# A change to a kernel

A Trainium2 kernel in Tile. Each change is traced through the code before it is run; then its result is given, and at the end why.

## The inputs

From the reference program:

~~~python
D_MODEL = 1024
BATCH = 1
SEQ = 2048
DEPTH = 1
MIX_WIDTH = D_MODEL
FOURIER_WIDTH = MIX_WIDTH // 2
FOURIER_GROUPS = 8
FOURIER_GROUP_DIM = FOURIER_WIDTH // FOURIER_GROUPS
HYENA_WIDTH = MIX_WIDTH - FOURIER_WIDTH
HYENA_ORDER = 2
SHORT_CONV = 3
POS_BANDS = 16
POS_EMB_DIM = 1 + 2 * POS_BANDS
FILTER_HIDDEN = 64
FILTER_INNER_LAYERS = 2
N_DIRECTIONS = 2
IN_WIDTH = FOURIER_WIDTH + (HYENA_ORDER + 1) * HYENA_WIDTH
D_FF = 4 * D_MODEL
DECAY_TARGET = 1e-2
FAST_DECAY_PCT = 0.3
SLOW_DECAY_PCT = 1.5
MAX_DECAY = math.log(DECAY_TARGET) / FAST_DECAY_PCT
MIN_DECAY = math.log(DECAY_TARGET) / SLOW_DECAY_PCT
EPS = 1e-5
kernel_name = 'hybrid_fnet_hyena_parallel_block'
_drawn_inputs = setup_inputs
def setup_inputs(seed: int = 0) -> dict:
    key = jax.random.key(seed)
    ks = jax.random.split(key, 20)
    f32 = jnp.float32
    def nrm(k, shape, scale):
        return jax.random.normal(k, shape, f32) * scale
    def gain(k, shape):
        return 1.0 + 0.02 * jax.random.normal(k, shape, f32)
    return {
        'x': jax.random.normal(ks[0], (BATCH, SEQ, D_MODEL), f32),
        'g_mix': gain(ks[1], (DEPTH, D_MODEL)),
        'w_in': nrm(ks[2], (DEPTH, D_MODEL, IN_WIDTH), D_MODEL ** -0.5),
        'conv_w': nrm(ks[3], (DEPTH, SHORT_CONV, (HYENA_ORDER + 1) * HYENA_WIDTH), SHORT_CONV ** -0.5),
        'conv_b': nrm(ks[4], (DEPTH, (HYENA_ORDER + 1) * HYENA_WIDTH), 0.01),
        'filt_w0': nrm(ks[5], (DEPTH, POS_EMB_DIM, FILTER_HIDDEN), POS_EMB_DIM ** -0.5),
        'filt_b0': nrm(ks[6], (DEPTH, FILTER_HIDDEN), 0.1),
        'filt_w_inner': nrm(ks[7], (DEPTH, FILTER_INNER_LAYERS, FILTER_HIDDEN, FILTER_HIDDEN), FILTER_HIDDEN ** -0.5),
        'filt_b_inner': nrm(ks[8], (DEPTH, FILTER_INNER_LAYERS, FILTER_HIDDEN), 0.1),
        'filt_freq': gain(ks[9], (DEPTH, FILTER_HIDDEN)),
        'filt_w_out': nrm(ks[10], (DEPTH, FILTER_HIDDEN, HYENA_ORDER * N_DIRECTIONS * HYENA_WIDTH), FILTER_HIDDEN ** -0.5),
        'long_d': nrm(ks[11], (DEPTH, HYENA_ORDER, HYENA_WIDTH), 0.1),
        'g_fourier': gain(ks[12], (DEPTH, FOURIER_WIDTH)),
        'g_hyena': gain(ks[13], (DEPTH, HYENA_WIDTH)),
        'w_out': nrm(ks[14], (DEPTH, MIX_WIDTH, D_MODEL), MIX_WIDTH ** -0.5),
        'g_mlp': gain(ks[15], (DEPTH, D_MODEL)),
        'w_fc1': nrm(ks[16], (DEPTH, D_MODEL, D_FF), D_MODEL ** -0.5),
        'w_fc2': nrm(ks[17], (DEPTH, D_FF, D_MODEL), D_FF ** -0.5),
        'g_final': gain(ks[18], (D_MODEL,)),
    }
def setup_inputs(seed=0):
    import zlib
    import numpy as np
    out = dict(_drawn_inputs(seed))
    spreads = {}
    factors = {'g_fourier': 5.386, 'g_hyena': 5.459, 'g_mlp': 3.789, 'g_final': 2.909}
    for name, (base, spread) in spreads.items():
        noise = np.random.default_rng([zlib.crc32(name.encode()), seed]).standard_normal(out[name].shape)
        drawn = base * np.exp(spread * noise) if base else spread * noise
        out[name] = __import__('jax').numpy.asarray(drawn.astype(out[name].dtype))
    for name, factor in factors.items():
        out[name] = (out[name] * factor).astype(out[name].dtype)
    return out
~~~

## The kernel

This version passes the check below. Parts that the changes do not touch are left out, as marked.

~~~python
import math
from contextlib import ExitStack
import numpy as np
import concourse.bass as bass
import concourse.tile as tile
from concourse import mybir
from concourse._compat import with_exitstack
F32 = mybir.dt.float32
FR = mybir.dt.float32r
BF16 = mybir.dt.bfloat16
AF = mybir.ActivationFunctionType
ALU = mybir.AluOpType
EPS = 1e-5
MAX_DECAY = math.log(1e-2) / 0.3
MIN_DECAY = math.log(1e-2) / 1.5
TAU = 2.0 * math.pi
MAGIC = 1.5 * 2.0**23
TAU_PARTS = (6.28125, 0.0019350051879882812, 3.019916e-07)
PI_IN = 3.1415925
def _tables():
    f32, f64 = np.float32, np.float64
    tau = 2.0 * np.pi
    T = {}
# ... lines 24 to 50 left out
    for sp in range(2):
# ... lines 52 to 85 left out
    FF = np.zeros((64, 2, 17, 2, 2, 64), f64)
# ... lines 87 to 91 left out
    R = np.zeros((2, 64, 128), f64)
# ... lines 93 to 102 left out
def _fourier_order():
    order = []
    for b in range(2):
        gs = range(4 * b, 4 * b + 4)
        order += [64 * g + k for g in gs for k in range(1, 32)]
        order += [64 * g + k for c in (gs[:2], gs[2:]) for k in (0, 32) for g in c]
        order += [64 * g + 64 - k for g in gs for k in range(1, 32)]
    return order
P = 128
NT = 16
ORDER = ("m1", "m2", "m6", "m5", "m7", "m3", "m4")
@with_exitstack
def hybrid_block(ctx: ExitStack, tc: tile.TileContext, A, out):
    nc = tc.nc
    DRAM, PSUM = bass.MemoryType.DRAM, bass.MemoryType.PSUM
    dram = ctx.enter_context(tc.tile_pool(name="dram", bufs=1, space=DRAM))
    def scratch(name, shape):
        return dram.tile(shape, F32, tag=name, name=name)
# ... lines 121 to 131 left out
    cpool = ctx.enter_context(tc.tile_pool(name="cpool", bufs=1))
    ps = ctx.enter_context(tc.tile_pool(name="ps", bufs=2, space=PSUM))
    small = ctx.enter_context(tc.tile_pool(name="small", bufs=8))
    def pool(name, side="left"):
        return tc.tile_pool(name=name, bufs=1, side=side, reuse_waits="tile")
    def pa(nm):
        return ps.tile([P, 512], F32, tag="a", name=nm, bufs=8)
    def load(pl, tag, shape, src, bufs=1):
        t = pl.tile(shape, F32, tag=tag, name=tag, bufs=bufs)
        nc.sync.dma_start(t, src)
        return t
    ident = load(cpool, "ident", [P, P], A["ident"])
    gmix = load(cpool, "gmix", [P, 8], A["g_mix"])
    ones = cpool.tile([P, P], F32, tag="ones", name="ones")
    nc.vector.memset(ones, 1.0)
    def split(hi, lo, src, scale=None, eng=None):
        if scale is None:
            nc.scalar.copy(hi, src)
            (eng or nc.vector).tensor_sub(lo, src, hi)
        else:
            nc.scalar.mul(hi, src, scale)
            nc.vector.scalar_tensor_tensor(out=lo, in0=src, scalar=scale, in1=hi, op0=ALU.mult, op1=ALU.subtract)
    def mm3(o, lh, ll, rh, rl, start, stop, more=False):
        nc.tensor.matmul(o, lhsT=lh, rhs=rh, start=start, stop=False, skip_group_check=more)
        nc.tensor.matmul(o, lhsT=lh, rhs=rl, start=False, stop=False, skip_group_check=more)
        nc.tensor.matmul(o, lhsT=ll, rhs=rh, start=False, stop=stop, skip_group_check=more)
    def rsqrt(v, pl, nm, keep=None):
        s, r = (pl.tile(list(v.shape), F32, tag=f"{a}_{nm}", name=f"{a}_{nm}") for a in ("sq", "rc"))
        q = pl.tile(list(v.shape), F32, tag=f"nw_{nm}{keep or ''}", name=f"nw_{nm}", bufs=keep)
# ... lines 161 to 172 left out
    def rms(src, width, junk, nm, keep=None):
        ssq = small.tile([P, 1], F32, tag="ssq", name=f"ssq_{nm}")
        nc.scalar.activation(junk, src, AF.Square, accum_out=ssq)
        v = small.tile([P, 1], F32, tag="var", name=f"v_{nm}")
        nc.vector.tensor_scalar(out=v, in0=ssq, scalar1=1.0 / width, scalar2=EPS, op0=ALU.mult, op1=ALU.add)
        return rsqrt(v, small, "s", keep)
    def transposed(src, nm):
        for b in (0, 4):
            pt = pa(f"pt_{nm}")
            for k in range(4):
                nc.tensor.transpose(pt[:, 128 * k : 128 * k + 128], src[:, 128 * (b + k) : 128 * (b + k) + 128], ident)
            yield b, pt.rearrange("p (k t) -> p k t", k=4)
    x_t = A["x"].rearrange("(p t) d -> p t d", t=NT)
    def fourier_weights(wp):
# ... lines 187 to 189 left out
        for k in range(9):
            if k < 8:
# ... lines 192 to 195 left out
                wt[k] = wp.tile([P, 4, 128], F32, tag="wt", name="wt", bufs=2)
                nc.scalar.copy(wt[k], p.rearrange("p (c d) -> p c d", c=4))
            if k:
# ... lines 199 to 201 left out
                wr = wp.tile([P, 512], F32, tag="wr", name="wr", bufs=2)
# ... lines 203 to 205 left out
    def filter_hidden(fh):
# ... lines 207 to 210 left out
        for half in range(2):
            cur = {}
            for layer in range(3):
                for q in (2 * half, 2 * half + 1):
# ... lines 215 to 218 left out
                    a = fh.tile([P, 512], F32, tag="arg", name="arg", bufs=2)
                    nc.vector.tensor_scalar(out=a, in0=p, scalar1=fb[:, layer : layer + 1], scalar2=fb[:, 3:4], op0=ALU.add, op1=ALU.mult)
                    n = fh.tile([P, 512], F32, tag="turn", name="turn")
# ... lines 222 to 226 left out
                    if layer < 2:
                        cur[q] = fh.tile([P, 512], F32, tag="hid", name="hid", bufs=2)
# ... lines 229 to 231 left out
                    emb = fh.tile([P, 8, P], F32, tag="emb", name="emb", bufs=2)
# ... lines 233 to 239 left out
    def weights_in(wp, sets, stage):
        w = {}
        for h, s in enumerate(sets):
            src = wfd if s < 0 else A["w_in"][:, (1536, 512, 1024)[s] : (1536, 512, 1024)[s] + 512]
            for k in range(8):
                hi, lo = (wp.tile([P, 512], FR, tag=f"{n}{h}{k}", name=f"{n}{h}{k}") for n in ("wh", "wl"))
                pl, tag, bufs = stage[(8 * h + k) % len(stage)]
                if tag != "xt":
                    t = pl.tile([P, 512], F32, tag=tag, name="st", bufs=bufs)
                    nc.sync.dma_start(t, src[128 * k : 128 * k + 128, :])
                elif k % 2 == 0:
                    two = pl.tile([P, 2, 512], F32, tag=tag, name="st2", bufs=bufs)
# ... lines 252 to 261 left out
    def project(ip, fx, cps, sets, uf):
# ... lines 263 to 265 left out
        def fetch(i):
            if uf is None and i < NT:
                t = order[i]
                xts[t] = fx.tile([P, 1024], F32, tag="xt", name="xt", bufs=2)
                for c in (slice(0, 512), slice(512, 1024)) if i == 0 else (slice(0, 1024),):
                    nc.sync.dma_start(xts[t][:, c], x_t[:, t, c])
        def norm(t, xt):
            junk = xt if t == 15 else ip.tile([P, 1024], BF16, tag="junk", name="junk")
            rx[t] = rms(xt, 1024, junk, "x", NT)
        def front(t):
            xh = ip.tile([P, 8, P], FR, tag="xh", name="xh", bufs=2)
            xl = ip.tile([P, 8, P], FR, tag="xl", name="xl", bufs=2)
            xc = ip.tile([P, 8, P], F32, tag="xc", name="xc", bufs=2)
# ... lines 279 to 290 left out
        def convolve(t, h, s, p, r):
            cp, cw = cps[h], cws[s]
            def term(j, tag, bufs):
                m = cp.tile([P, 512], F32, tag=f"{tag}_{h}", name=tag, bufs=bufs)
                nc.vector.scalar_tensor_tensor(out=m, in0=p, scalar=r, in1=cw[:, j, :], op0=ALU.mult, op1=ALU.mult)
                return m
            def neighbour(j, d):
                full = cp.tile([P, 512], F32, tag=f"m2_{h}", name="full")
                nc.scalar.mul(full, p, r)
                m = cp.tile([P, 512], F32, tag=f"nb{j}_{h}", name="nb")
# ... lines 301 to 309 left out
            def finish(acc, m, tt):
                nc.vector.tensor_add(acc, acc, m)
                nc.sync.dma_start(gd[s][:, tt, :], acc)
# ... lines 313 to 335 left out
        after = [[i + 1] if h == 0 and i < 15 else [] for i, h in parts]
        if uf is not None:
            after[1:3] = [], [2]
        for at, (i, h) in enumerate(parts):
# ... lines 340 to 366 left out
            if at % 2:
                yield
    def turned(dst, c, src):
        nc.vector.transpose(dst.rearrange("p c f e -> p c e f")[:, 8 * c : 8 * c + 8], src)
    def fourier(fp, uf, e1f, ffs):
        groups = [(0,)] + [(f, f + 1) for f in range(1, 17, 2)]
        G = fp.tile([P, 128, 32, 2], F32, tag="Gf", name="Gf")
# ... lines 374 to 379 left out
        def rows(i):
            n, p = len(groups[i]), pa("pf2")
            neg = fp.tile([P, 2, P], F32, tag="neg", name="neg", bufs=2)[:, 0:n]
# ... lines 383 to 398 left out
            sb = fp.tile([P, 2, 2, 62], F32, tag="sb", name="sb", bufs=2)[:, 0:n]
            nc.scalar.copy(sb, v[:, :, 132:256].rearrange("p s (c j) -> p s c j", c=2))
            row = fp.tile([P, 2, 388], F32, tag="row", name="row", bufs=2)[:, 0:n]
            def part(c, w):
                return row[:, :, c : c + 2 * w].rearrange("p s (c j) -> p s c j", c=2)
# ... lines 404 to 412 left out
    def filters(ctx, tp, fx, fp, gp, zp, zzs, norms, emb, wo, e1k, f2, dk8, tabs):
        e1h, e1l = (fp.tile([P, P], FR, tag=n, name=n) for n in ("e1h", "e1l"))
        split(e1h, e1l, e1k)
        longd = fp.tile([P, 8], F32, tag="longd", name="longd")
# ... lines 417 to 419 left out
        class Unit:
            def __init__(self, ct, n):
                self.ct, self.n = ct, n
            def generate(self, q):
                if q == 0:
                    i = units.index(self)
                    if i in (1, 4):
                        k = zp.tile([P, 2, 8, 32, 16], FR, tag="zz", name="k")
                        self.k = [k[:, j] for j in range(2)]
                    else:
                        self.k = [(sp if i in (2, 5, 7) else fp).tile([P, 8, 32, 16], FR, tag=n, name=n) for n in ("kh", "kl")]
                    self.acc = fp.tile([P, 4, 128], F32, tag="acc", name="acc", bufs=2)
# ... lines 432 to 438 left out
                for i in range(4):
                    nc.tensor.matmul(
                        p[:, 128 * i : 128 * i + 128], lhsT=emb[:, 4 * q + i, :], rhs=wo[:, self.n, 128 * self.ct : 128 * self.ct + 128], start=True, stop=True
                    )
                k4 = fp.tile([P, 4, 128], F32, tag="kt", name="kt", bufs=2)
                nc.vector.tensor_mul(k4, p.rearrange("p (l c) -> p l c", l=4), dec)
                if q == 0:
                    self.k0 = fp.tile([1, 128], F32, tag="k0", name="k0", bufs=2)
                    nc.vector.tensor_copy(self.k0, k4[0:1, 0, :])
                hi, lo = (t.rearrange("p c l j -> p l c j")[:, 4 * q : 4 * q + 4] for t in self.k)
                split(hi, lo, k4.rearrange("p l (c j) -> p l c j", c=8), None, nc.gpsimd if q % 2 and self is not units[7] else nc.vector)
                if q == 0:
                    nc.scalar.square(self.acc, k4)
                else:
                    sq = fp.tile([P, 4, 128], F32, tag="sqr", name="sqr", bufs=2)
# ... lines 454 to 458 left out
            def normalise(self):
                i = units.index(self)
                p = pa("psum_k")
                nc.tensor.matmul(p[:, 0:1], lhsT=self.acc[:, 0, :], rhs=ones[:, 0:1], start=True, stop=True)
                v = fp.tile([P, 1], F32, tag="vk", name="vk", bufs=2)
                nc.vector.tensor_scalar(out=v, in0=p[:, 0:1], scalar1=EPS, scalar2=None, op0=ALU.add)
                self.sc = rsqrt(v, fp, "k", 8)
                self.dk = fp.tile([P, 1], F32, tag="dk", name="dk", bufs=2)
                nc.vector.tensor_scalar(out=self.dk, in0=v, scalar1=self.sc, scalar2=longd[:, i : i + 1], op0=ALU.mult, op1=ALU.mult)
                if self.n:
                    both = fp.tile([P, 1], F32, tag="both", name="both", bufs=2)
                    nc.vector.tensor_scalar(out=both, in0=self.sc, scalar1=units[i - 4].sc, scalar2=None, op0=ALU.mult)
                    self.diag = fp.tile([P, 128], F32, tag="diag", name="diag")
                    nc.scalar.mul(self.diag, ident, both)
            def skip(self):
                p = pa("pdk")[0:1, 0:128]
                nc.tensor.matmul(p, lhsT=self.dk, rhs=ident, start=True, stop=False)
                nc.tensor.matmul(p, lhsT=ones[0:1, 0:1], rhs=self.k0, start=False, stop=True)
                hi, lo = (t[0:1, :, 0, :] for t in self.k)
                k0 = p.rearrange("p (c j) -> p c j", c=8)
                nc.scalar.copy(hi, k0)
                nc.vector.tensor_sub(lo, k0, hi)
                if self.n:
                    p = pa("pdiag")
                    nc.tensor.matmul(p[:, 0:128], lhsT=ones, rhs=self.diag, start=True, stop=True)
                    nc.scalar.copy(norms[:, self.ct], p[:, 0:128])
            def scale(self, q, eng):
                z = zzs[0][:, 4 * q : 4 * q + 4, 128 * self.ct : 128 * self.ct + 128]
                eng.tensor_mul(z, z, norms[:, self.ct : self.ct + 1, :].broadcast_to([P, 4, 128]))
            def stage1(self, c):
                if c == 0 and self is units[7]:
                    self.G = fp.tile([P, 64, 32, 2], F32, tag="kh", name="Gk")
                elif c == 0:
                    self.G = gp.tile([P, 64, 32, 2], F32, tag="Gk", name="Gk")
                p = pa("pk1")
                mm3(p, e1h, e1l, self.k[0][:, c], self.k[1][:, c], True, True)
                turned(self.G, c, p.rearrange("p (l c e) -> p c e l", c=8, e=2))
            def stage2(self, q):
                p = pa("pk2")
                for j in range(4):
                    nc.tensor.matmul(p[:, 128 * j : 128 * j + 128], lhsT=f2[:, 4 * q + j, :], rhs=self.G[:, :, 4 * q + j], start=True, stop=True)
                if q % 2 == 0:
                    self.ks = sp.tile([P, 8, 128], F32, tag="ks", name="ks", bufs=3)
                nc.scalar.copy(self.ks[:, 4 * (q % 2) : 4 * (q % 2) + 4, :], p.rearrange("p (f c) -> p f c", f=4))
                if q % 2:
                    dst = kd[self.ct][self.n].rearrange("h p s x -> (p s) h x")[:, :, 512 * q - 512 : 512 * q + 512]
                    nc.sync.dma_start(dst, self.ks.rearrange("p (h f) c -> p h (f c)", h=1).broadcast_to([P, 2, 1024]))
        units = [Unit(ct, n) for n in range(2) for ct in range(4)]
        decs = {}
        def decay(k):
            if k < 32:
                u, q = units[k // 4], 8 * (k % 4)
                pl, tag = (fx, "xt") if k >= 8 and k % 2 else (fp, "dec")
                decs[k] = pl.tile([P, 8, 128], F32, tag=tag, name="dec", bufs=2)
                nc.sync.dma_start(decs[k], A["decay"][u.ct][:, q : q + 8, :])
        for u in units[:2]:
            for q in range(8):
# ... lines 516 to 520 left out
                yield
        sp = ctx.enter_context(pool("spectra", "right"))
        GENERATE = [(3, 5, 7, 7, 9, 11, 13, 15)] * 5 + [(7, 8, 9, 10, 11, 12, 13, 15)]
        LOAD = {(5, 0): 0, (5, 8): 1, (6, 0): 2, (6, 8): 3}
        SCALE = {(6, 5): 0, (6, 6): 1, (6, 8): 2, (6, 9): 3, (6, 10): 4, (6, 11): 5, (7, 10): 6, (7, 12): 7}
        LAST = ((), (), (), (), (), (0, 1, 2), (3, 4, 5), (6, 7))
        for i, u in enumerate(units):
            new = units[i + 1] if i < 7 else None
            def others(step):
# ... lines 530 to 533 left out
                if (i, step) == (6, 5):
                    tabs.append(tp.tile([P, 32, P], F32, tag="emb", name="f2h"))
                    for f in range(0, 32, 8):
                        nc.sync.dma_start(tabs[0][:, f : f + 8], A["f2"][:, f : f + 8])
                if (i, step) in LOAD:
                    cs = slice(128 * LOAD[i, step], 128 * LOAD[i, step] + 128)
                    if not zzs:
                        zzs.append(zp.tile([P, NT, 512], F32, tag="zz", name="zz"))
# ... lines 542 to 561 left out
    def hyena(hp, wp, rp, zz, e1, b1, f2, a2, work):
        def big(nm):
            return (rp if nm == "W" else wp).tile([P, 64, 32, 2], F32, tag=nm, name=nm, bufs=1 if nm == "W" else 2)
        class Block:
            def __init__(self, n, ct):
                self.n, self.ct = n, ct
                self.cs = slice(128 * ct, 128 * ct + 128)
                self.y, self.ahead = {}, {}
            def load(self):
                self.xg = hp.tile([P, NT, 128], F32, tag="xg", name="xg", bufs=2)
                nc.sync.dma_start(self.xg, gd[1 + self.n][:, :, self.cs])
            def spectrum(self, q):
                if self is blocks[7] and q > 3:
                    if q == 4:
                        self.room = rp.tile([P, 4, 2, 4, 128], F32, tag="W", name="ks4")
                    ks = self.room[:, q - 4]
                else:
                    ks = hp.tile([P, 2, 4, 128], F32, tag="ks", name="ks", bufs=4)
                src = kd[self.ct][self.n].rearrange("h p s x -> (h p) s x")[:, :, 512 * q : 512 * q + 512]
                nc.sync.dma_start(ks.rearrange("p s f c -> p s (f c)"), src)
                if q == 0:
                    nc.scalar.copy(ks[64:65, 0, 0, :], ks[64:65, 1, 0, :])
                    for h in (0, 64):
                        nc.gpsimd.memset(ks[h : h + 1, 1, 0, :], 0.0)
                return ks
            def first(self, c):
                if c == 0:
                    self.G = big("G")
                p = pa("pz1")
                lo = 128 * self.ct + 16 * c
                for sp in range(2):
                    nc.tensor.matmul(p[:, 256 * sp : 256 * sp + 256], lhsT=e1[:, sp, :], rhs=zz[:, :, lo : lo + 16], start=True, stop=True)
                turned(self.G, c, p.rearrange("p (l c e) -> p c e l", c=8, e=2))
            def second(self, q):
                ks = self.ahead.pop(q) if q in self.ahead else self.spectrum(q)
                p = pa("pz2")
                for j in range(4):
                    nc.tensor.matmul(p[:, 128 * j : 128 * j + 128], lhsT=f2[:, 4 * q + j, :], rhs=self.G[:, :, 4 * q + j], start=True, stop=True)
                p3 = p.rearrange("p (f c) -> p f c", f=4)
                zs = hp.tile([P, 4, 128], F32, tag="zs", name="zs", bufs=4)
                nc.scalar.mul(zs[0:64], p3[64:128], -1.0)
                nc.scalar.copy(zs[64:128], p3[0:64])
                y = hp.tile([P, 4, 128], F32, tag="y", name="y", bufs=5)
                nc.vector.tensor_mul(y, p3, ks[:, 0])
                nc.gpsimd.tensor_mul(zs, zs, ks[:, 1])
                (nc.gpsimd if q in ((0, 1) if self is blocks[7] else (0, 1, 2, 3)) else nc.vector).tensor_add(y, y, zs)
                self.y[q] = y
            def inverse(self, q):
                if q == 0:
                    self.V = big("V")
                p = pa("pv")
                for j in range(4):
                    nc.tensor.matmul(p[:, 128 * j : 128 * j + 128], lhsT=a2[:, 4 * q + j, :], rhs=self.y[q][:, j, :], start=True, stop=True)
                nc.scalar.copy(self.V[:, :, 4 * q : 4 * q + 4].rearrange("p c f e -> p f c e"), p.rearrange("p (f c e) -> p f c e", f=4, e=2))
            def turn(self, c):
                if c == 0:
                    self.W = big("G" if self is blocks[6] else "W")
                turned(self.W, c, self.V.rearrange("p c f e -> p c e f")[:, 8 * c : 8 * c + 8])
            def gate(self, q):
                p = pa("pb")
                for sp in range(2):
                    h = slice(64 * sp, 64 * sp + 64)
                    rows = self.W[:, :, 16 * sp + 4 * q : 16 * sp + 4 * q + 4].rearrange("p c l e -> p l c e")
                    nc.tensor.matmul(p[h], lhsT=b1[:, h], rhs=rows, start=True, stop=True)
                nc.vector.tensor_mul(
                    zz[:, 4 * q : 4 * q + 4, self.cs], p.rearrange("p (t c) -> p t c", t=4), self.xg[:, 4 * q : 4 * q + 4, :]
                )
        LAG = 3
        TURNS = ((0,), (1,), (2, 3), (4, 5), (6, 7))
        LAST = ((0,), (1, 2), (3, 4), (5, 6), (7,))
        FIRSTS = ((0, 1), (2, 3), (4,), (5,), (6,), (7,), (), ())
        blocks = [Block(n, ct) for n in range(2) for ct in range(4)]
        for k in range(4):
            blocks[0].ahead[k] = blocks[0].spectrum(k)
            nc.sync.dma_start(a2[:, 8 * k : 8 * k + 8], A["a2"][:, 8 * k : 8 * k + 8])
        for c in range(8):
            blocks[0].first(c)
        for i in range(8):
            cur, old, older, new = (blocks[j] if 0 <= j < 8 else None for j in (i, i - 1, i - 2, i + 1))
            for q in range(8):
                if new and q == 7:
                    new.ahead[0] = new.spectrum(0)
                cur.second(q)
                if older and q == 1:
                    for k in range(4):
                        older.gate(k)
# ... lines 648 to 669 left out
                if new:
                    for c in FIRSTS[q]:
                        new.first(c)
        old, older = blocks[7], blocks[6]
        for q in range(8 - LAG, 8):
            old.inverse(q)
# ... lines 676 to 692 left out
    class Out:
        def __init__(self, wp, zp, zz, gy):
            self.wp, self.zp, self.zz, self.gy, self.w, self.begun = wp, zp, zz, gy, [], {}
            self.raw, self.r = {}, {}
        def load(self, hp, k):
            self.raw[k] = hp.tile([P, 2, 4, 128], F32, tag="ks", name="ost", bufs=4).rearrange("p s f c -> p (s f c)")
            nc.sync.dma_start(self.raw[k], A["w_out"][128 * k : 128 * k + 128, :])
        def weights(self, hp, k):
            if k not in self.raw:
                self.load(hp, k)
            if k % 2 == 0:
                n = "GVGV"[k // 2]
                self.pair = self.wp.tile([P, 32, 128], F32, tag=n, name=n, bufs=2).bitcast(FR).rearrange("p (n f) c -> p n (f c)", n=4)
            hi, lo = (self.pair[:, 2 * (k % 2) + j, :] for j in range(2))
            split(hi, lo, self.raw[k], self.gy[:, k : k + 1])
            self.w.append((hi, lo))
        def fourier_rows(self, t, pl, tag, bufs, late=None):
            yf = pl.tile([P, 4, P], F32, tag=tag, name="yf", bufs=bufs)
            if late is not None:
                nc.scalar.copy(yf[:, 0, 0:1], late)
            src = yfd.rearrange("(b q) f c -> q f b c", b=2)
            dst = yf.rearrange("p (b n) c -> p b (n c)", b=2)
            nc.sync.dma_start(dst[0:64], src[:, t, :, 0:256])
            nc.sync.dma_start(dst[64:128], src[:, 16 - t, :, 132:388] if t else src[:, 16, :, 0:256])
            return yf.rearrange("p n c -> p (n c)")
        def parts(self, yn, yh, yl, t=0):
            pt = pa("pt_y")
            for k in range(4):
                nc.tensor.transpose(pt[:, 128 * k : 128 * k + 128], yn[:, 128 * k : 128 * k + 128], turn if t else ident)
            split(yh, yl, pt.rearrange("p (k t) -> p k t", k=4))
            return yh, yl
        def norms(self, hp):
            for t in tokens[0:2]:
                junk = hp.tile([P, 512], BF16, tag="yjunk", name="yjunk")
                self.r[t] = rms(self.zz[:, t, :], 512, junk, "h")
        def multiply(self, p, parts, g, h):
            cols = slice(512 * h, 512 * h + 512)
            for k in range(4):
                w = self.w[4 * g + k]
                mm3(p, parts[0][:, k, :], parts[1][:, k, :], w[0][:, cols], w[1][:, cols], g == 0 and k == 0, g == 1 and k == 3)
        def ahead(self, hp, late):
# ... lines 734 to 737 left out
            for y in rows:
                junk = hp.tile([P, 512], BF16, tag="yjunk", name="yjunk")
                nc.scalar.mul(y, y, rms(y, 512, junk, "f"))
            yield
            for t, yn in zip(tokens, rows):
                fronts.append(self.parts(yn, *(hp.tile([P, 4, P], F32, tag="y", name=n, bufs=5).bitcast(FR) for n in ("yh", "yl")), t))
            yield
            for t, f in zip(tokens, fronts):
                self.begun[t] = [pa("po") for _ in range(2)]
                for h in range(2):
                    self.multiply(self.begun[t][h], f, 0, h)
                yield
    tokens = [8 * blk + j + 4 * h for blk in range(2) for j in range(4) for h in range(2)]
    def project_out(op, work, rp, b):
        quarter = [P, 4, P]
        for tag, shape, dt, bufs in (
# ... lines 754 to 760 left out
            ("es1", quarter, F32, 1),
            *((f"ea{h}{n}", quarter, FR, 1) for n in ("m1", "m2") for h in "hl"),
            ("oyn", [P, 512], F32, 2),
            ("oyf", quarter, F32, 2),
# ... lines 765 to 767 left out
        ):
            op.tile(shape, dt, tag=tag, name=tag, bufs=bufs)
        def front(t):
            r = []
            for g in range(2):
                if g == 0 and t in work.begun:
                    r.append(None)
                    continue
                y = work.zz[:, t, :] if g else work.fourier_rows(t, op, "oyf", 2)
                yn = op.tile([P, 512], F32, tag="oyn", name="oyn", bufs=2)
                yh, yl = (op.tile([P, 4, P], FR, tag=n, name=n, bufs=4) for n in ("oyh", "oyl"))
                nc.scalar.mul(yn, y, work.r[t] if g and t in work.r else rms(y, 512, yn, "fh"[g]))
                r.append(work.parts(yn, yh, yl, 0 if g else t))
            return r
        def back(t, f, z):
            xt = op.tile([P, 1024], F32, tag="oxt", name="oxt", bufs=2)
            nc.sync.dma_start(xt, x_t[:, t, :])
            x2 = op.tile([P, 1024], F32, tag="ox2", name="ox2", bufs=2)
# ... lines 786 to 796 left out
        def rows_up(x2, wait=()):
            hm = op.tile([P, 1024], F32, tag="hm", name="hm")
            r = rms(x2, 1024, hm, "m")
            nc.vector.scalar_tensor_tensor(out=hm, in0=x2, scalar=r, in1=gml, op0=ALU.mult, op1=ALU.mult)
            for t in wait:
                nc.scalar.copy(t[:, 0:4:2, 0:1], hm[:, 0:2].rearrange("p (k f) -> p k f", k=2))
            dst = op.tile([P, 8, P], F32, tag="raw", name="raw", bufs=3)
            for b, pt in transposed(hm, "m"):
                nc.scalar.copy(dst[:, b : b + 4], pt)
            return dst
        def combine(blk, j, left, right):
            b11, b21, b12, b22 = left[:, 0:4], left[:, 4:8], right[:, 0:4], right[:, 4:8]
            t1, t2, t3, t4 = (op.tile([P, 4, P], F32, tag="tb", name=n, bufs=4) for n in ("t1", "t2", "t3", "t4"))
            eng = nc.vector if 4 * blk + j == 7 else nc.gpsimd
            eng.tensor_sub(t1, b12, b11)
            eng.tensor_sub(t2, b22, t1)
            eng.tensor_sub(t3, b22, b12)
            eng.tensor_sub(t4, b21, t2)
            for n, src in {"m1": b11, "m2": b21, "m3": b22, "m4": t4, "m5": t1, "m6": t2, "m7": t3}.items():
                nc.sync.dma_start(bd[blk][n][:, :, 128 * j : 128 * j + 128], src)
        fronts, old, left = [front(t) for t in tokens[0:3]], None, None
        early = {}
        for i in range(NT + 1):
            if i == 11:
                wa, wb = fc1_weights(rp, 0, 0, old[:, 0:1])
                a11, a12 = wa[:, 0:4], wa[:, 4:8]
                sums = [op.tile([P, 4, P], F32, tag=f"es{j}", name=f"es{j}") for j in range(2)] + [a11, a12]
                for n, src in (("m1", a11), ("m2", a12), ("m5", sums[0]), ("m6", sums[1])):
                    if n == "m5":
                        fc1_sums(nc.gpsimd, wa, wb, sums)
                    early[n] = [op.tile([P, 4, P], FR, tag=f"ea{h}{n}", name=f"ea{h}{n}") for h in "hl"]
                    split(*early[n], src, None, nc.gpsimd)
            if i == 15:
                zf = work.zp.tile([P, NT, 512], FR, tag="zz", name="zf")
                for n, j in (("m1", 0), ("m2", 8)):
                    b[n] = zf[:, j : j + 4], zf[:, j + 4 : j + 8]
                    fc1_tokens(b, 0, n)
            if i < NT:
                x2 = back(tokens[i], *fronts.pop(0))
            else:
                begun = [pa("p1u"), pa("p1m")]
                for p, n in zip(begun, ("m1", "m2")):
                    fc1_product(p, early[n], b[n], True)
                following = fc1_weights(rp, 1, 1)
                ahead = {}
                for n, tag, src in (("m1", "oyn", following[0][:, 0:4]), ("m2", "oyf", following[0][:, 4:8])):
                    ahead[n] = [op.tile([P, 4, P], FR, tag=tag, name=f"eb{h}{n}", bufs=2) for h in "hl"]
                    split(*ahead[n], src)
                for n, tag in (("m5", "G"), ("m6", "V"), ("m3", "G"), ("m7", "V")):
                    t = work.wp.tile([P, 32, 128], F32, tag=tag, name=f"b{n}", bufs=2).bitcast(FR).rearrange("p (n f) c -> p n (f c)", n=8)
# ... lines 847 to 851 left out
            if i == 1:
                gml = load(op, "gml", [P, 1024], A["g_mlp"].broadcast_to([P, 1024]))
            if old is not None:
                up = rows_up(old, [b[n][0] for n in ("m5", "m6", "m7")] if i == NT else ())
                if i % 2:
                    left = up
                else:
                    with tc.high_priority(offset=450 if i == NT else 0):
                        combine(*divmod((i - 1) // 2, 4), left, up)
            old = x2
        with tc.high_priority(offset=500):
            for n in ("m5", "m6"):
                fc1_split(b, n)
        begun += [pa(f"p1{n}") for n in "vum"]
        for p, n in zip(begun[3:], ("m1", "m2")):
            fc1_product(p, ahead[n], b[n], True)
        fc1_product(begun[2], early["m5"], b["m5"], True)
        m1, c = (t.rearrange("p k f -> p (k f)") for t in sums[0:2])
        nc.scalar.copy(m1, begun[0])
        fc1_activate(c, begun[1], m1, nc.scalar, 0, "m1")
        fc1_product(begun[0], early["m6"], b["m6"], False)
        return (wa, wb), following, begun
    w1v = A["w_fc1"].rearrange("(k p) f -> p k f", p=P)
    def fc1_weights(rp, f, pair, late=None):
        r = []
        for j, i in enumerate((f, f + 16)):
            t = rp[:, 2 * pair + j, :].rearrange("p (k f) -> p k f", k=8)
            if late is not None:
                nc.scalar.copy(t[:, 0, 0:1], late)
            nc.sync.dma_start(t, w1v[:, :, 128 * i : 128 * i + 128])
            r.append(t)
        return r
    def fc1_load(b, blk, n):
        nc.sync.dma_start(b[n][1].bitcast(F32), bd[blk][n])
    def fc1_split(b, n, eng=None):
        hi, lo = b[n]
        for k in (slice(0, 2), slice(2, 4)):
            split(hi[:, k], lo[:, k], lo[:, k].bitcast(F32), None, eng)
    def fc1_tokens(b, blk, n):
        fc1_load(b, blk, n)
        fc1_split(b, n)
    def fc1_product(p, a, b, start):
        for k in range(4):
            mm3(p, a[0][:, k, :], a[1][:, k, :], b[0][:, k, :], b[1][:, k, :], start and k == 0, k == 3, not start)
    def fc1_sums(eng, wa, wb, s):
        a11, a12, a21, a22 = wa[:, 0:4], wa[:, 4:8], wb[:, 0:4], wb[:, 4:8]
        eng.tensor_add(s[0], a21, a22)
        eng.tensor_sub(s[1], s[0], a11)
        eng.tensor_sub(s[2], a11, a21)
        eng.tensor_sub(s[3], a12, s[1])
    def fc1_activate(c, p, other, queue, f, n):
# ... lines 903 to 906 left out
        if f < 31:
            if other is not None:
                nc.scalar.activation(c, c, AF.Relu)
            nc.scalar.square(c, c)
# ... lines 911 to 914 left out
    def fc1_store(c, queue, f, n):
        blk, f = divmod(f, 16)
        queue.dma_start(ad[blk][n][f], c)
    w2v = A["w_fc2"].rearrange("(f p) d -> p f d", p=P)
    left, right = slice(0, 512), slice(512, 1024)
    def fc2_rows(blk, n, g):
        f, f2 = slice(2 * g, 2 * g + 2), slice(2 * g + 16, 2 * g + 18)
        b = {
            "m1": w2v[:, f, left],
            "m2": w2v[:, f2, left],
            "m3": w2v[:, f2, right],
            "m4": td[:, f, 2],
            "m5": td[:, f, 0],
            "m6": td[:, f, 3],
            "m7": td[:, f, 1],
        }
        return ad[blk][n][f].rearrange("f p t -> p f t"), b[n]
    def fc2_product(p, j, a, b, start):
        tk = slice(128 * j, 128 * j + 128)
        for g in range(2):
            mm3(p, a[0][:, g, tk], a[1][:, g, tk], b[0][:, g, :], b[1][:, g, :], start and g == 0, g == 1, not start)
    def fc1(mp, rp, zp, b, first, following, begun):
        def weights(wa, wb, step):
            a = {}
            a11, a12, a22 = wa[:, 0:4], wa[:, 4:8], wb[:, 4:8]
            def put(n, src, eng=None):
                a[n] = [mp.tile([P, 4, P], FR, tag=f"a{h}", name=f"a{h}{n}", bufs=9) for h in "hl"]
                split(*a[n], src, None, eng)
            if step == 0:
                s = None, None, a11, a12
            else:
                if step > 1:
                    put("m1", a11)
                    put("m2", a12, nc.gpsimd)
                s = [mp.tile([P, 4, P], F32, tag="sa", name=f"s{j}", bufs=4) for j in range(4)]
                fc1_sums(nc.gpsimd, wa, wb, s)
                put("m6", s[1])
                put("m5", s[0], nc.gpsimd)
            put("m7", s[2])
            put("m3", s[3], nc.gpsimd)
            put("m4", a22, nc.gpsimd)
            return a
        def keep(p, nm):
            t = mp.tile([P, 512], F32, tag="keep", name=nm, bufs=4)
            nc.scalar.copy(t, p)
            return t
        def activate(f, half, h, p, other):
            c = mp.tile([P, 512], F32, tag="c", name="c", bufs=11)
            n = {(0, 0): "m1", (1, 0): "m2", (1, 1): "m4"}.get((half, h))
            fc1_activate(c, p, other, nc.sync if f < 30 else nc.scalar, f, n)
            acts[f, half, h] = c
        def sums(f):
            a11, a12, a21, a22 = (acts.pop((f, *k)) for k in ((0, 0), (1, 0), (0, 1), (1, 1)))
            s1, s2, s4 = (mp.tile([P, 512], F32, tag="c", name=n, bufs=11) for n in ("s1", "s2", "s4"))
            nc.vector.tensor_add(s1, a21, a22)
            nc.vector.tensor_sub(s2, s1, a11)
            nc.vector.tensor_sub(a21, a11, a21)
            nc.vector.tensor_sub(s4, a12, s2)
            for n, t in (("m6", s2), ("m5", s1), ("m3", s4), ("m7", a21)):
                fc1_store(t, nc.sync if f < 30 else nc.scalar, f, n)
        acts = {}
        mp.tile([P, 512], F32, tag="c", name="c", bufs=11)
        mp.tile([P, 512], F32, tag="keep", name="keep", bufs=4)
        for h in "hl":
            mp.tile([P, 4, P], FR, tag=f"a{h}", name=f"a{h}", bufs=9)
        mp.tile([P, 4, P], F32, tag="sa", name="sa", bufs=4)
        b["m4"] = [mp.tile([P, 4, 512], FR, tag=f"b{h}m4", name=f"b{h}m4") for h in "hl"]
        with tc.high_priority(offset=700):
            fc1_load(b, 0, "m4")
            old, nxt = None, weights(*first, 0)
        with tc.high_priority(offset=200):
            for n in ("m7", "m4", "m3"):
                fc1_split(b, n)
        acts[0, 0, 0] = mp.tile([P, 512], F32, tag="c", name="c0", bufs=11)
        nc.sync.dma_start(acts[0, 0, 0], ad[0]["m1"][0])
        for i in range(33):
            def use(p, a, n, start, step):
                if n in a:
                    fc1_product(p, a[n], b[n], start)
                if step == 15:
                    fc1_tokens(b, 1, n)
            if i < 32:
                a = nxt
                if i < 31:
                    nxt = weights(*(fc1_weights(rp, (i + 1) % 16, 1 - i % 2) if i else following), i + 1)
                pu, pm = (pa("p1u"), pa("p1m")) if i > 1 else begun[3 * i : 3 * i + 2]
                use(pu, a, "m1", True, i)
                if i:
                    m1 = keep(pu, "km1")
            if old:
                use(old["u"], old["a"], "m4", False, i - 1)
                activate(i - 1, 1, 0, old["u"], None)
            if i < 32:
                use(pm, a, "m2", True, i)
                if i:
                    activate(i, 0, 0, pm, m1)
            if old:
                use(old["v"], old["a"], "m3", False, i - 1)
                activate(i - 1, 0, 1, old["v"], old["u2"])
                sums(i - 1)
            if i < 32:
                use(pu, a, "m6", False, i)
                with tc.high_priority(offset=400 if i in (0, 15, 16, 17) else 0):
                    u2 = keep(pu, "ku2")
                pv = pa("p1v") if i else begun[2]
                use(pv, a, "m5", True, i)
                use(pu, a, "m7", False, i)
                u3 = keep(pu, "ku3")
                activate(i, 1, 1, pv, u3)
                old = {"u": pu, "v": pv, "a": a, "u2": u2}
        zf = zp.tile([P, 8, 2, 512], FR, tag="zz", name="zf")
        fc2_begun = {}
        for i, n in enumerate(("m1", "m2")):
            parts = []
            for j, v in enumerate(fc2_rows(0, n, 0)):
                t = rp[:, 2 * i + j, :].rearrange("p (f c) -> p f c", f=2)
                nc.sync.dma_start(t, v)
                parts.append((zf[:, 4 * i + 2 * j], zf[:, 4 * i + 2 * j + 1]))
                split(*parts[j], t)
            fc2_begun[n] = [pa("p2" + "um"[i]) for _ in range(4)]
            for j, p in enumerate(fc2_begun[n]):
                fc2_product(p, j, *parts, True)
        return fc2_begun
    def fc2(mp, blk, gfin, begun):
        out_t = out.rearrange("(p t) d -> p t d", t=NT)
        todo = {
            "m1": ("u", True, (0, 0)),
            "m2": ("m", True, (0, 0)),
            "m6": ("u", False, (0, 1)),
            "m5": ("v", True, (1, 1)),
            "m3": ("v", False, (0, 1)),
            "m7": ("u", False, (1, 1)),
# ... lines 1047 to 1049 left out
        if begun:
            steps = [(0, n, e) for e in range(2) for n in ("m1", "m2")] + steps[4:]
        held, raws, parts, acc = {}, {}, {}, {}
        def fetch(k):
            if k < len(steps) and not (begun and k < 2):
                g, n, e = steps[k]
                raws[k] = [load(mp, tag, [P, 2, 512], v, bufs) for (tag, bufs), v in zip((("ra", 10), ("rb", 11)), fc2_rows(blk, n, 2 * g + e))]
        def prepare(k):
            if k in raws:
                parts[k] = []
                for side, t in zip("ab", raws.pop(k)):
                    hl = [mp.tile([P, 2, 512], FR, tag="q", name=f"q{side}{h}{steps[k][1]}", bufs=16) for h in "hl"]
                    split(*hl, t)
                    parts[k].append(hl)
        def residual(t0):
            for t in range(t0, t0 + 4):
                acc[t] = load(mp, "acc", [P, 1024], x2d[:, 8 * blk + t, :], 12)
        junk = mp.tile([P, 1024], BF16, tag="mjunk", name="mjunk")
        def finish(i):
            t = acc[i]
            r = rms(t, 1024, junk, "o")
            nc.vector.scalar_tensor_tensor(out=t, in0=t, scalar=r, in1=gfin, op0=ALU.mult, op1=ALU.mult)
            nc.sync.dma_start(out_t[:, 8 * blk + i, :], t)
        ssq = {}
        def squares(i, c):
            s = small.tile([P, 1], F32, tag="ssq", name="ssq_l")
            nc.scalar.activation(junk[:, c], acc[i][:, c], AF.Square, accum_out=s)
            nc.gpsimd.tensor_mul(acc[i][:, c], acc[i][:, c], gfin[:, c])
            return s
        def finish_last(i):
            s, v = squares(i, left), small.tile([P, 1], F32, tag="var", name="v_l")
            nc.vector.tensor_add(s, s, ssq[i])
            nc.vector.tensor_scalar(out=v, in0=s, scalar1=1.0 / 1024, scalar2=EPS, op0=ALU.mult, op1=ALU.add)
            r = rsqrt(v, small, "s")
            for c, queue in ((right, nc.scalar), (left, nc.sync)):
                t = acc[i][:, c]
                if queue is nc.scalar:
                    nc.scalar.mul(t, t, r)
                else:
                    nc.vector.tensor_scalar(out=t, in0=t, scalar1=r, scalar2=None, op0=ALU.mult)
                queue.dma_start(out_t[:, 8 * blk + i, c], t)
        def use(k, j):
            g, n, e = steps[k]
            bank, start, (rows, cols) = todo[n]
            if k in parts:
                if start and e == 0:
                    held[bank, j] = pa(f"p2{bank}")
                fc2_product(held[bank, j], j, *parts[k], start and e == 0)
            else:
                held[bank, j] = begun[n][j]
            if e == 0:
                return
            i = j + 4 * rows
            t = acc[i][:, 512 * cols : 512 * cols + 512]
            nc.vector.tensor_add(t, t, held[bank, j])
            if g == 3 and blk == 1 and i in (6, 7):
                if n == "m7":
                    ssq[i] = squares(i, right)
                elif n == "m4":
                    finish_last(i)
            elif g == 3 and n in ("m3", "m4"):
                finish(i)
        AHEAD = 8
        with tc.high_priority(offset=300):
            for k in range(5 if begun else 4):
                fetch(k)
# ... lines 1116 to 1136 left out
    def run(*steps):
        live = list(steps)
        while live:
            live = [g for g in live if next(g, live) is not live]
    fxs = ctx.enter_context(ExitStack())
    fx = fxs.enter_context(pool("fx"))
    with pool("ip") as ip, pool("cp1") as cp1:
        with pool("cp0", "right") as cp0:
            run(project(ip, fx, (cp0, cp1), (1, 2), None), filter_hidden(cp0), fourier_weights(cp0))
        zstack, tabs, early = (ctx.enter_context(ExitStack()) for _ in range(3))
        zp = zstack.enter_context(pool("zp", "right"))
        uf = zp.tile([P, NT, 512], F32, tag="zz", name="uf")
# ... lines 1149 to 1152 left out
        def second_weights(room, tiles):
            rows = A["w_fc2"].rearrange("(h f p) d -> p h f d", h=2, p=P)
            room = room.rearrange("p f c -> p (f c)").rearrange("p (n h d) -> p n h d", n=2, h=2)
            for f, tile_f in enumerate(tiles):
                t = room[:, f % 2]
                nc.scalar.copy(t[:, 0, 0:1], uf[:, tile_f, 0:1])
                nc.sync.dma_start(t, rows[:, :, f, :])
                b11, b12, b21, b22 = (t[:, h, 512 * e : 512 * e + 512] for h in range(2) for e in range(2))
# ... lines 1161 to 1166 left out
        def tables():
# ... lines 1168 to 1171 left out
            got.append(cpool.tile([8, 128], F32, tag="dk8", name="dk8"))
            for n in range(2):
                nc.sync.dma_start(got[-1][4 * n : 4 * n + 4, :], A["long_d"].rearrange("a (c n) j -> n (a c) j", n=2)[n])
            f2, emb = (pl.tile([P, 32, P], F32, tag=n, name=n) for pl, n in ((tp, "f2"), (tp, "emb")))
# ... lines 1176 to 1185 left out
            for f in (1, 5, 9, 11, 13, 15):
# ... lines 1187 to 1191 left out
                t = fx.tile([P, n, 2, P], F32, tag="xt" if n > 2 else "st", name="ff", bufs=6 - n)
# ... lines 1193 to 1200 left out
    norms = early.enter_context(pool("norms", "right")).tile([P, 4, 128], F32, tag="norms", name="norms")
# ... lines 1202 to 1214 left out
    zz, = zzs
    b1 = load(tabs.enter_context(pool("tabs2", "right")), "b1", [P, P], A["b1"])
    with pool("raws") as rp:
        with pool("wts") as wp:
# ... lines 1219 to 1222 left out
            raws = rp.tile([P, 32, 128], F32, tag="W", name="W").rearrange("p (n f) c -> p n (f c)", n=4)
# ... lines 1224 to 1229 left out
    with pool("fc2") as mp:
        mp.tile([P, 2, 512], F32, tag="ra", name="ra", bufs=10)
        mp.tile([P, 2, 512], F32, tag="rb", name="rb", bufs=11)
        mp.tile([P, 2, 512], FR, tag="q", name="q", bufs=16)
        mp.tile([P, 1024], BF16, tag="mjunk", name="mjunk")
        mp.tile([P, 1024], F32, tag="gfin", name="gfin")
        mp.tile([P, 1024], F32, tag="acc", name="acc", bufs=12)
# ... lines 1237 to 1239 left out
def kernel(**inputs):
# ... lines 1241 to 1268 left out
    for name, a in arrays.items():
        a = np.ascontiguousarray(a)
        feed[f"in_{name}"] = a
        A[name] = nc.dram_tensor(f"in_{name}", a.shape, mybir.dt.from_np(a.dtype), kind="ExternalInput").ap()
    out = nc.dram_tensor("out_0", (2048, 1024), F32, kind="ExternalOutput").ap()
# ... lines 1274 to 1278 left out
~~~

## The check

Each version is built for the chip and then run in the instruction-level simulator with its race detector on. The run must end, and the outputs must be finite and agree with the reference within bounds. A version can fail by a data race, a semaphore race, a deadlock, NaN or inf, wrong values, a read of memory that it has not written, or a refusal by the build. The simulator fills memory that was never written with NaN and refuses most reads of bytes that still belong to an earlier tile. Tile gives a tile its slot at its first write; tiles of one tag take their slots in the order in which the code first writes them, while other ready work may be reordered; a deadlock over slots is found when the kernel is built. The race detector takes semaphore waits and drains, with what follows from them, as order. Queue order serves between TensorE's matmuls and transposes, except in the row-tile case below; on another engine it does not order a compute instruction's write after an earlier compute instruction's read, whatever the distance. It also counts as data races, when nothing orders them, two engines on one PSUM bank and 32-partition quadrant, reads included; two matmuls from different row tiles of one tiling mode into one bank and quadrant; and two Pool instructions in which different Q7 cores both read or both write the same 16 partitions, the cores being counted from each operand's start partition. A wait on an engine's compute instruction covers its earlier compute instructions. Most reads of SBUF or PSUM bytes last written under another tensor's name are refused, padding included.

## Change 1, to the kernel above

~~~diff
--- before.py
+++ after.py
@@ -584,14 +584,26 @@
                     for h in (0, 64):
                         nc.gpsimd.memset(ks[h : h + 1, 1, 0, :], 0.0)
                 return ks
-            def first(self, c):
-                if c == 0:
-                    self.G = big("G")
-                p = pa("pz1")
-                lo = 128 * self.ct + 16 * c
-                for sp in range(2):
-                    nc.tensor.matmul(p[:, 256 * sp : 256 * sp + 256], lhsT=e1[:, sp, :], rhs=zz[:, :, lo : lo + 16], start=True, stop=True)
-                turned(self.G, c, p.rearrange("p (l c e) -> p c e l", c=8, e=2))
+            def first(self, s):
+                if s == 0:
+                    self.G, self.z1 = big("G"), {}
+                for sp, c in ((0, s), (1, s - 1)):
+                    if not 0 <= c < 8:
+                        continue
+                    p = pa("pz1") if sp == 0 else self.z1[c][0]
+                    h, lo = slice(64 * sp, 64 * sp + 64), 128 * self.ct + 16 * c
+                    m = nc.tensor.matmul(p[:, 256 * sp : 256 * sp + 256], lhsT=e1[h, sp, :], rhs=zz[h, :, lo : lo + 16], start=True, stop=True)
+                    if sp == 0:
+                        self.z1[c] = p, m
+                    else:
+                        tc.add_manual_dep(
+                            m.ins,
+                            self.z1[c][1].ins.name,
+                            mybir.DependencyInfo(mybir.DependencyClass.Sync, mybir.DependencyReason.ANTI),
+                            reason="halves of the partitions into one bank",
+                        )
+                if s:
+                    turned(self.G, s - 1, self.z1.pop(s - 1)[0].rearrange("p (l c e) -> p c e l", c=8, e=2))
             def second(self, q):
                 ks = self.ahead.pop(q) if q in self.ahead else self.spectrum(q)
                 p = pa("pz2")
@@ -629,13 +641,13 @@
         LAG = 3
         TURNS = ((0,), (1,), (2, 3), (4, 5), (6, 7))
         LAST = ((0,), (1, 2), (3, 4), (5, 6), (7,))
-        FIRSTS = ((0, 1), (2, 3), (4,), (5,), (6,), (7,), (), ())
+        FIRSTS = ((0, 1), (2, 3), (4,), (5,), (6,), (7,), (8,), ())
         blocks = [Block(n, ct) for n in range(2) for ct in range(4)]
         for k in range(4):
             blocks[0].ahead[k] = blocks[0].spectrum(k)
             nc.sync.dma_start(a2[:, 8 * k : 8 * k + 8], A["a2"][:, 8 * k : 8 * k + 8])
-        for c in range(8):
-            blocks[0].first(c)
+        for s in range(9):
+            blocks[0].first(s)
         for i in range(8):
             cur, old, older, new = (blocks[j] if 0 <= j < 8 else None for j in (i, i - 1, i - 2, i + 1))
             for q in range(8):
@@ -954,9 +966,10 @@
             put("m3", s[3], nc.gpsimd)
             put("m4", a22, nc.gpsimd)
             return a
-        def keep(p, nm):
+        def keep(p, nm, i):
             t = mp.tile([P, 512], F32, tag="keep", name=nm, bufs=4)
-            nc.scalar.copy(t, p)
+            with tc.high_priority(offset=400 if i in (0, 15, 16, 17) else 0):
+                nc.scalar.copy(t, p)
             return t
         def activate(f, half, h, p, other):
             c = mp.tile([P, 512], F32, tag="c", name="c", bufs=11)
@@ -1000,7 +1013,7 @@
                 pu, pm = (pa("p1u"), pa("p1m")) if i > 1 else begun[3 * i : 3 * i + 2]
                 use(pu, a, "m1", True, i)
                 if i:
-                    m1 = keep(pu, "km1")
+                    m1 = keep(pu, "km1", i)
             if old:
                 use(old["u"], old["a"], "m4", False, i - 1)
                 activate(i - 1, 1, 0, old["u"], None)
@@ -1014,12 +1027,11 @@
                 sums(i - 1)
             if i < 32:
                 use(pu, a, "m6", False, i)
-                with tc.high_priority(offset=400 if i in (0, 15, 16, 17) else 0):
-                    u2 = keep(pu, "ku2")
+                u2 = keep(pu, "ku2", i)
                 pv = pa("p1v") if i else begun[2]
                 use(pv, a, "m5", True, i)
                 use(pu, a, "m7", False, i)
-                u3 = keep(pu, "ku3")
+                u3 = keep(pu, "ku3", i)
                 activate(i, 1, 1, pv, u3)
                 old = {"u": pu, "v": pv, "a": a, "u2": u2}
         zf = zp.tile([P, 8, 2, 512], FR, tag="zz", name="zf")
~~~

### Trace

1. The diff, hunk by hunk.
- Hunk 1 rewrites `Block.first`. Step `s` issues the `sp=0` matmul of chunk `s` and the `sp=1` matmul of chunk `s-1`. Operands shrink to 64 partitions, `e1[h, sp, :]` and `zz[h, ...]`. A manual Sync edge is added, and `turned` lags one step. It touches PSUM tag "a" (`bufs=8`), `self.G`, `zz` and the new dict `self.z1`.
- Hunk 2 adds step 8 to `FIRSTS` at q=6, and the prologue runs `range(9)`.
- Hunk 3 gives `keep` an argument `i` and moves the `high_priority` block inside it.
- Hunks 4 and 5 pass `i` in the three `keep` calls, so `ku3` also gains priority at i in (0, 15, 16, 17), and `km1`, called only `if i:`, at i in (15, 16, 17).

2. Trips of `first(s)`.
- s=0: `G` and `z1` are made. The pair (0,0) allocates `p` and writes columns 0:256. The pair (1,-1) is skipped, and `if s:` skips `turned`.
- s=1: (0,1) takes a new `p` and writes 0:256. (1,0) writes columns 256:512 of `z1[0][0]`. `turned(G, 0, ...)` pops key 0.
- s=4: (0,4) and (1,3) run, then chunk 3 is turned.
- s=8: (0,8) fails `0 <= c < 8`. (1,7) runs and chunk 7 is turned.
Chunks 0 to 7 each get both column halves before their transpose. The offset `lo = 128*ct + 16*c` is the old one, at most 128·3+112+16 = 512, the width of `zz`.

3. Are all nine steps called for later blocks? `FIRSTS` lists 0,1 | 2,3 | 4 | 5 | 6 | 7 | 8 over q=0 to 6. Step 8 falls at q=6 of trip i. The first read of `new.G` is `cur.second(0)` in trip i+1, so `G` is complete by then. The first write of `G` moves from step 0 to step 1, both inside q=0, which leaves the first-write order of tag "G" as it was, including against `big("G" if self is blocks[6] ...)`.

4. Are the operands legal? For `sp=0`, `lhsT` and `rhs` both start at partition 0 with K=64. For `sp=1` both start at 64. The Trainium skill, "TensorE: Matmul & The Clock Gate", says the row tile follows the start partition of both SBUF operands, at 0/32/64/96. Both agree in each case. The output keeps 128 partitions by 256 fp32 columns (16 × 16 moving elements), half of one 2 KiB bank. Nothing here is refused.

5. Does the value survive the shorter contraction? Before, each matmul summed over 128 partitions of `e1[:, sp, :]`. It now sums over partitions 64·sp to 64·sp+63 only. The results match if `e1[:, sp, :]` is zero outside that half. The old form produced two column halves from the same `rhs` under two tables indexed by `sp`, and `gate` pairs `sp` with `slice(64*sp, 64*sp+64)`, which fits a half-zero table. The lines that fill `e1` in `_tables` are left out, so this is not decided here.

6. Two row tiles into one bank, same chunk. The `sp=0` and `sp=1` matmuls of chunk c are different row tiles of one tiling mode, writing one bank on all four quadrants. The Trainium skill, "PSUM — Partial Sum Buffer", says different row tiles must not access one bank at once and that software must synchronise them. Queue order does not count here. The added edge is `add_manual_dep(m.ins, self.z1[c][1].ins.name, ...Sync...)`, from the `sp=1` matmul to the `sp=0` matmul of the same `c`. `z1[c]` is set at step c, read at step c+1, and popped only after that read. The direction matches the program order: the later instruction names the earlier. All eight pairs of every block carry the edge.

7. Neighbours on TensorE inside a step. At step s the `sp=0` matmul of chunk s (rows 0:64) sits beside the `sp=1` matmul of chunk s-1 (rows 64:128), unsynchronised. Their tiles are both live, since chunk s-1 is released only after `turned`, and each `pa` tile is `[P, 512]` fp32, a whole bank. The banks differ, so no collision arises. The next step's `sp=0` matmul takes a third tile.

8. Slot reuse across row tiles. A new `pz1` tile may take the bank of an earlier `pz1` whose last writer was the other row tile. That slot is freed only after its `nc.vector.transpose`, which waits on both matmuls. The new first write waits on that release, so the order runs through the VectorE read.

9. Written-bits. Both halves use `start=True, stop=True`. The second `start` clears the bits of the bank but leaves columns 0:256 as data, and nothing accumulates afterwards. Matmuls issued between the halves target other banks.

10. Could PSUM slots deadlock? One `pz1` tile is now held from one q to the next. Its completion at the next step comes after that step's new `pa("pz1")` in first-write order. Between them the printed code opens `pz2`, and at q=1 four `pb` tiles. Each of these is released by its own readers (`tensor_mul`, copies), and none needs the held tile. `pz2` reads `cur.G`, not `new.G`. One pinned slot plus one new one leaves six of eight turning over. After q=6 nothing is held, and block 7 has `new` as None, so the late long-lived `po` tiles of `ahead` meet no `pz1` from trip 7. In trip 6 the overlap depends on lines 648 to 669, which are left out. `turned` into a new `G` needs a "G" slot at the same q as before.

11. `keep` priority. All three calls pass `i`. Priority alters scheduling only, and dependences still come from the tiles. The copies of `pu` sit between `use(pu, ..."m1")`, `"m6"` and `"m7"`, in the same program order as before. The "keep" tag has `bufs=4`: `m1` of trip i is freed by `activate(i,0,0)`, `u3` by `activate(i,1,1)`, and `u2` by `activate(i,0,1)` in trip i+1. In code order at most two are live at once, `u2` of i-1 with `m1`, then `u2` with `u3`, and first writes keep code order. Raising a copy that is already gated by its matmul adds no cycle.

12. Weighing. No printed line leads to a fault. The riskiest new access is the `sp=1` matmul into the bank just written from the other row tile, and the Sync edge in `tc.add_manual_dep(m.ins, self.z1[c][1].ins.name, ...)` closes it. Remaining doubt lies first in the zero half of `e1`, which would give wrong values, then in slot pressure on tag "a". The version is expected to pass.

Verdict before the run: it passes the check (chance of passing: 72 in 100).

### Result

The version failed with a data race.

~~~text
PsumBankConflict: PSUM bank conflict (core 0): PE WRITE(pz1_5735) and the earlier PE WRITE(pz1_5735) both use PSUM bank 0, partitions 0-31, and nothing orders them: the earlier instruction is PE instruction #2554 and engine PE is only synchronized with PE instructions through #2529. PSUM collision: two Tensor Engine matmuls from different row tiles (stationary operands at SBUF partitions 0 and 64, tiling mode 64x128) write the same PSUM bank quadrant (partitions 0-127 and 0-127) without ordering. The PE array runs different row tiles of one tiling mode concurrently; on trn2 this is NRT error 1004 (PSUM_COLLISION) at 4 or more fp32 columns per matmul and silently wrong sums at 1-2 columns.
Prior Instruction I-5736 :  PE Matmult wait:S[Activation_49]>=470 out=[dt.float32@pz1_5735_set:[[512, 128], [1, 256]]] in=[dt.float32@zz_5233_set:[[8192, 64], [512, 16], [1, 16]], dt.float32@e1z_2591_set:[[256, 64], [1, 128]]] start_tensor_calc=True stop_tensor_calc=True tile_size=(64, 128) tile_position=(0, 0) 
Current Instruction I-5739 :  PE Matmult out=[dt.float32@pz1_5735_set+256:[[512, 128], [1, 256]]] in=[dt.float32@zz_5233_set+524288:[[8192, 64], [512, 16], [1, 16]], dt.float32@e1z_2591_set+16512:[[256, 64], [1, 128]]] start_tensor_calc=True stop_tensor_calc=True tile_size=(64, 128) tile_position=(64, 0)  update:S[PE_49]+=3
~~~

## Trying a fix

The message names two TensorE writes of tile pz1_5735: I-5736 from row tile 0 into columns 0:256, and I-5739 from row tile 64 into columns 256:512. These are the `sp=0` and `sp=1` matmuls of chunk 0, issued at steps 0 and 1 of `blocks[0].first`, the very pair that step 6 held closed. I-5739 carries an update but no wait; PE is synchronized through #2529, while I-5736 is #2554. So the `add_manual_dep` call, though marked Sync, gave no semaphore wait between these two instructions of one engine, and queue order does not serve across row tiles. All eight chunks share this. A repair that keeps the two row tiles in one bank needs a real wait or an explicit drain between the two matmuls. Separate PSUM tiles would split the 32-wide blocks that `turned` transposes, so the order should run through another engine touching the bank.

~~~diff
--- before.py
+++ after.py
@@ -591,18 +591,12 @@
                     if not 0 <= c < 8:
                         continue
-                    p = pa("pz1") if sp == 0 else self.z1[c][0]
+                    p = pa("pz1") if sp == 0 else self.z1[c]
                     h, lo = slice(64 * sp, 64 * sp + 64), 128 * self.ct + 16 * c
-                    m = nc.tensor.matmul(p[:, 256 * sp : 256 * sp + 256], lhsT=e1[h, sp, :], rhs=zz[h, :, lo : lo + 16], start=True, stop=True)
+                    nc.tensor.matmul(p[:, 256 * sp : 256 * sp + 256], lhsT=e1[h, sp, :], rhs=zz[h, :, lo : lo + 16], start=True, stop=True)
                     if sp == 0:
-                        self.z1[c] = p, m
-                    else:
-                        tc.add_manual_dep(
-                            m.ins,
-                            self.z1[c][1].ins.name,
-                            mybir.DependencyInfo(mybir.DependencyClass.Sync, mybir.DependencyReason.ANTI),
-                            reason="halves of the partitions into one bank",
-                        )
+                        self.z1[c] = p
+                        nc.scalar.copy(p[0:1, 256:257], p[0:1, 0:1])
                 if s:
-                    turned(self.G, s - 1, self.z1.pop(s - 1)[0].rearrange("p (l c e) -> p c e l", c=8, e=2))
+                    turned(self.G, s - 1, self.z1.pop(s - 1).rearrange("p (l c e) -> p c e l", c=8, e=2))
             def second(self, q):
                 ks = self.ahead.pop(q) if q in self.ahead else self.spectrum(q)
~~~

The ScalarE copy reads column 0, so it waits on the `sp=0` matmul, and writes column 256, so the `sp=1` matmul must wait on the copy before overwriting that element with `start=True`. Two cross-engine waits thus order the row tiles, and no new tile is needed. Risks: 64 more ScalarE instructions reshape the schedule around tag "a", and wrong values could appear if `e1` is not zero in the dropped halves. Both look minor beside the closed race. Chance of passing: 85 in 100.

The patched version passed the check.

The run confirms that the order through ScalarE removes the race and that the halved contraction stays within bounds; the patched version was not run on a chip. The patch cures the fault: each `sp=1` matmul now waits for the copy, which waits for the `sp=0` matmul of its chunk. It gives up the manual edge and adds ScalarE work, but row tiles of neighbouring chunks, which write different banks, stay unordered. The `keep` hunks were not tested alone.

## Why change 1 failed

The deciding rule comes from the message and from the Trainium skill, "PSUM — Partial Sum Buffer": different row tiles must not write one bank at once, and software must synchronise them. The old code was safe because `lhsT=e1[:, sp, :]` spanned all the partitions, a single row tile, so queue order sufficed. A chip could fail too if the two writes overlap in time.

The trace in hindsight. Step 6 found the exact pair and the rule, then closed it on words that are true but show no wait: "The direction matches the program order: the later instruction names the earlier. All eight pairs of every block carry the edge." It assumed, without checking, that a manual `Sync` edge between two TensorE instructions becomes a semaphore wait; step 12 repeated that the edge "closes it", so its "No printed line leads to a fault" is false too. In the failing version no instruction of another engine touches `p` between its two matmuls, since `turned` comes after both, so safety hung wholly on builder behaviour that no printed line shows. That should have left the race open and ranked first. The lesser doubts of step 12 did not materialise in the simulator: the patched version keeps `e1[h, sp, :]` and the held `pz1` tile. Step 2 gives 512 as the most that `lo` reaches; `lo` is at most 496 and 512 is the end of the slice, which does not bear on the fault.

To carry over. When a change makes two matmuls from different row tiles write one PSUM bank and 32-partition quadrant, do not count a manual dependency edge between the two TensorE instructions as a wait. Look for separate PSUM tiles, or for waits that order the second matmul after the first, such as those made by another engine's access to that bank between them.
